# A change to a kernel

A Trainium2 kernel in raw Bass. Each change is traced through the code before it is run; then its result is given, and at the end why.

## The inputs

From the reference program:

~~~python
D_MODEL = 1024
BATCH = 1
SEQ = 256
DEPTH = 2
N_META = 16
BLOCK = 128
PAD = BLOCK - N_META
MLA_HEADS = 8
MLA_NOPE = 64
MLA_ROPE = 32
MLA_QK = MLA_NOPE + MLA_ROPE
MLA_V = 64
Q_LORA = 384
KV_LORA = 256
ROPE_BASE = 10000.0
FOX_HEADS = 8
FOX_DIM = 64
CONV_WIDTH = 3
D_FF = 4 * D_MODEL
EPS = 1e-6
NEG = -1e30
N_EVEN = (DEPTH + 1) // 2
N_ODD = DEPTH // 2
ATTN_SPLITS = (Q_LORA, KV_LORA, MLA_ROPE, FOX_HEADS * FOX_DIM, FOX_HEADS * FOX_DIM, FOX_HEADS * FOX_DIM, FOX_HEADS)
ATTN_IN = Q_LORA + KV_LORA + MLA_ROPE + 3 * FOX_HEADS * FOX_DIM + FOX_HEADS
MIX_OUT = MLA_HEADS * MLA_V + FOX_HEADS * FOX_DIM
N_MIXERS = 2
N_ATTN_LAYERS = (DEPTH + 1) // 2
N_MLSTM_LAYERS = DEPTH // 2
DA_HEADS = 8
DA_HEAD_DIM = 64
DA_V_DIM = 2 * DA_HEAD_DIM
DA_PROJ = 3 * DA_HEADS * 2 * DA_HEAD_DIM
Q_BLOCK = 128
REL_BUCKETS = 32
REL_MAX_DIST = 128
ML_HEADS = 4
ML_V_DIM = D_MODEL // ML_HEADS
ML_QK_DIM = ML_V_DIM // 2
ML_CHUNK = 64
CONV_WIDTH_2 = 4
D_FF_2 = 4 * D_MODEL
def setup_inputs(seed=0):
    out = dict(first_inputs(seed))
    for name, value in second_inputs(seed + 1).items():
        if name != "x":
            out[name + "_2"] = value
    return out
def setup_inputs(seed=0):
    import zlib
    import numpy as np
    out = dict(_drawn_inputs(seed))
    spreads = {}
    factors = {'g_mix': 3.331,
     'g_mlp': 3.057,
     'g_cq': 8.0,
     'g_ckv': 8.0,
     'g_q_mla': 8.0,
     'g_k_mla': 8.0,
     'g_q_fox': 8.0,
     'g_k_fox': 8.0,
     'b_forget': 64.0,
     'attn_lambda_q1_2': 200.0,
     'attn_lambda_k1_2': 3.395,
     'attn_lambda_q2_2': 23.208,
     'mlstm_norm_2': 13.216,
     'mlstm_b_i_2': 200.0,
     'mlstm_conv_b_2': 200.0,
     'mlstm_head_norm_2': 128.321,
     'rel_bias_2': 4.664,
     'attn_norm_2': 8.0,
     'attn_lambda_k2_2': 8.0,
     'attn_subln_2': 8.0,
     'mlp_norm_2': 8.0,
     'mlstm_conv_w_2': 4.613}
    for name, (base, spread) in spreads.items():
        noise = np.random.default_rng([zlib.crc32(name.encode()), seed]).standard_normal(out[name].shape)
        drawn = base * np.exp(spread * noise) if base else spread * noise
        out[name] = __import__('jax').numpy.asarray(drawn.astype(out[name].dtype))
    for name, factor in factors.items():
        out[name] = (out[name] * factor).astype(out[name].dtype)
    return out
~~~

## The kernel

This version passes the check below. Parts that the changes do not touch are left out, as marked.

~~~python
from contextlib import ExitStack
import concourse.bass as bass
from concourse import mybir
F32 = mybir.dt.float32
F32R = mybir.dt.float32r
ALU = mybir.AluOpType
ACT = mybir.ActivationFunctionType
P = 128
D = 1024
KB = D // P
N_META, SEQ = 16, 256
T = N_META + SEQ
HALO = N_META - 2
FF = 4 * D
FB = FF // P
EPS = 1e-6
LAMBDA_INIT = 0.2
NEG = -1e30
EXP_MAX = 88.0
TQ = 96
NT = 3
HEADS = 8
NOPE, ROPE, QK, DV = 64, 32, 96, 64
# ... lines 24 to 30 left out
TS = S // P
BUCKETS = 32
# ... lines 33 to 37 left out
RING = 4
PSR = 4
MISC = 4
def tiles96():
    return [(i * TQ, min(TQ, T - i * TQ)) for i in range(NT)]
# ... lines 43 to 50 left out
def shape_constants():
# ... lines 52 to 60 left out
    onehot = np.zeros((BUCKETS + 1, 3 * P), f)
# ... lines 62 to 105 left out
VEC_A = [("g_mix", 16, P), ("g_mlp", 16, P), ("g_cq", CQB, P), ("g_ckv", CKVB, P), ("conv_w", 24, P),
         ("g_q_mla", 1, QK), ("g_k_mla", 1, QK), ("g_q_fox", 1, FOX), ("g_k_fox", 1, FOX), ("b_forget", 1, HEADS)]
VEC_B = [("attn_norm_2", 8, P), ("attn_subln_2", 1, P), ("mlstm_norm_2", 8, P), ("mlstm_conv_w_2", 32, P),
         ("mlstm_conv_b_2", 8, P), ("mlstm_head_norm_2", 8, P), ("mlp_norm_2", 16, P), ("final_norm_2", 8, P),
         ("mlstm_b_i_2", 1, ML_HEADS), ("mlstm_b_f_2", 1, ML_HEADS)]
def rows_of(vecs):
    at, n = {}, 0
    for name, r, _ in vecs:
        at[name] = n
        n += r
    return at, n
def build(nc, d, out):
    blocks, base = plan()
    n_blocks = len(blocks)
    B = {k: v[0] for k, v in base.items()}
    G = {k: v[1] for k, v in base.items()}
    last_block = {}
    for b, (_, g, _) in enumerate(blocks):
# ... lines 124 to 131 left out
    row_a, na = rows_of(VEC_A)
    row_b, nb = rows_of(VEC_B)
    FULL, HALOED, LAST = (0, T), (HALO, T - HALO), (N_META, S)
# ... lines 135 to 140 left out
    with ExitStack() as ctx:
        def sb(name, shape, dt=F32, at=ctx):
            return at.enter_context(nc.sbuf_tensor(name, shape, dt))
        def sem(name):
            return ctx.enter_context(nc.semaphore(name))
        PS = ctx.enter_context(nc.psum_tensor("PS", [P, 8, 512], F32))
# ... lines 147 to 152 left out
        ident, ones = sb("ident", [P, P]), sb("ones", [P, P])
        vrow_a, vrow_b = sb("vrow_a", [na, P]), sb("vrow_b", [nb, P])
        vec_a, vec_b = sb("vec_a", [P, na]), sb("vec_b", [P, nb])
# ... lines 156 to 160 left out
        lam = sb("lam", [P, 12])
# ... lines 162 to 164 left out
        with ExitStack() as s:
            x_tok, meta_tok = sb("x_tok", [P, TS, D], F32, s), sb("meta_tok", [N_META, D], F32, s)
            onehot, rel = sb("onehot", [BUCKETS + 1, 3 * P], F32, s), sb("rel", [BUCKETS + 1, HEADS], F32, s)
            rel_rows = sb("rel_rows", [HEADS, 3 * P], F32, s)
            lam_in, lam_tmp = sb("lam_in", [P, 4, DV], F32, s), sb("lam_tmp", [P, 2, DV], F32, s)
        with ExitStack() as s:
            qf, kf = sb("qf", [FOX + 2, HEADS, T], F32, s), sb("kf", [FOX + 2, HEADS, T], F32, s)
            qm, km = sb("qm", [QK, HEADS, T], F32, s), sb("km", [QK, HEADS, T], F32, s)
            vT = sb("vT", [P, HEADS, T], F32, s)
            vtok = sb("vtok", [TQ, NT, 2 * HEADS * DV], F32, s)
# ... lines 175 to 220 left out
        Z = {n: sem(n) for n in names}
# ... lines 222 to 245 left out
        def at(buf, n, tok):
            return buf[:, bass.ds(n * T + tok[0], tok[1])]
# ... lines 248 to 251 left out
        def gain(n, k):
            which, col = GAIN[n]
            return (vec_a if which == "a" else vec_b)[:, bass.ds(k + col, 1)]
        def va(name, k=0, lo=0, hi=P):
            return vec_a[lo:hi, row_a[name] + k:row_a[name] + k + 1]
        def vb(name, k=0, lo=0, hi=P):
            return vec_b[lo:hi, row_b[name] + k:row_b[name] + k + 1]
# ... lines 259 to 262 left out
        def bank(stage, o):
            return (O[stage] + o) % PSR
        def norm_id(n):
            return n if n == 0 else n + 2
        N_A = 2 * HEADS * NT
        N_D = HEADS * TS
# ... lines 269 to 275 stand in the diff
        MAP_BANK = ((0, 1), (2, 5))
        D_FLIP_AT = (4, 7)
        D_T_BANK = 3
        O_BANK = (6, 7)
        def fox_rs(c):
# ... lines 281 to 285 left out
        def a_tile(n):
            hd, i = n // NT, n % NT
            t0, rows = tiles96()[i]
            return hd, i, t0, rows, t0 + rows
        @block.sync
        def _(sp):
            def load(g, src, i=0, width=2 * P, kbs=KB):
                if g >= RAW:
                    sp.wait_ge(w_lo, i + (last_block[g - RAW] + 1))
                dst = raw[g % RAW][:, 0:kbs * width].rearrange("p (k c) -> p k c", k=kbs)
                sp.dma_start(dst, src).then_inc(raw_ready[g % RAW], 16)
# ... lines 297 to 299 left out
            def mlp(m):
                with sp.Fori(0, FB // 8) as i:
                    for jj in range(4):
                        load(G[f"up{m}"] + jj, kpn(UPW[m])[:, :, bass.ds(i * D + jj * 2 * P, 2 * P)], i * 8)
                with sp.Fori(0, 2) as i:
# ... lines 305 to 308 left out
            def thirds(stage, w, step=1):
                with sp.Fori(0, 3 // step + step // 2) as i:
                    for jj in range(4):
                        load(G[stage] + jj, kpn(w)[:, :, bass.ds(i * step * D + jj * 2 * P, 2 * P)], i * 8)
            wa = d["w_in_attn"][0]
# ... lines 314 to 319 stand in the diff
                load(G["a_uq"] + n, kpn(d["w_uq"][0])[:, :, n * 2 * QK:(n + 1) * 2 * QK], width=2 * QK, kbs=CQB)
            for n in range(HEADS // 2):
                load(G["a_ukv"] + n, kpn(d["w_ukv"][0])[:, :, n * 2 * P:(n + 1) * 2 * P], kbs=CKVB)
            linear("a_out", d["w_out_attn"][0], range(0, D, 2 * P))
            mlp(0)
# ... lines 325 to 336 left out
            for a in range(TS):
                sp.wait_ge(Z["out_left"], a + 1)
                sp.wait_ge(Z["out_right"], a + 1)
                sp.dma_start(out[0, a * P:(a + 1) * P, :], x_tok[:, a, :]).then_inc(Z["out_sent"], 16)
            sp.wait_ge(Z["out_sent"], 16 * TS)
        @block.scalar
        def _(act):
            A = nc.scalar.activation
            def split_hi(b, i=0, per=8):
                if b >= n_blocks:
                    return
                g = blocks[b][1]
                act.wait_ge(raw_ready[g % RAW], i * (16 * (per // 2 // RAW)) + 16 * (g // RAW + 1))
                if b >= RING:
                    act.wait_ge(w_used, i * per + (b - RING + 1))
                A(part_view(whi, b), raw_view(b), ACT.Copy).then_inc(w_hi, 1)
            def rms(idx, dst, width, count, done, upto):
                act.wait_ge(Z["norm_mm"], idx + 1)
                A(lnv[:, 0:count], PS[:, MISC, 0:count], ACT.Ln, bias=eps[:, 0:1], scale=1.0 / width).then_inc(Z["norm_ln"], 1)
                act.wait_ge(Z["norm_ln"], idx + 1)
                A(dst[:, 0:count], lnv[:, 0:count], ACT.Exp, scale=-0.5).then_inc(done, 1)
                act.wait_ge(done, upto)
            def norm(n, tok):
                rms(norm_id(n), rstd, D, tok[1], Z["rstd_ready"], n + 1)
            def residual(n, k, tok, ready, i=0):
                kk = i * 4 + k
                act.wait_ge(ready[0], i * 4 + ready[1])
                if n < 8:
                    A(at(xh, kk, tok), at(h, kk, tok), ACT.Copy, scale=gain(n, kk)).then_inc(Z["x_hi"], 1)
                if 9 * n + k > 1:
                    act.wait_ge(Z["acc_ready"], i * 4 + (9 * n + k))
                A(sq[:, k % 2, 0:tok[1]], at(h, kk, tok), ACT.Square).then_inc(Z["sq_ready"], 1)
# ... lines 369 to 374 left out
            def mlp(m, tok):
# ... lines 376 to 385 left out
                def down(i):
                    for j in range(16):
                        if j < 15:
                            split_hi(B[dn] + j + RING + (16 * i if m == 3 else 0), 0 if m == 3 else i, 16)
                        if j % 8 >= 6:
                            o = 2 * (j // 8) + j % 8 - 6
                            if m == 3:
                                residual(8, 4 * i + o, tok, (Z["h_ready"], 8 * m + 4 * i + o + 1))
                            else:
                                residual(2 * m + 2, o, tok, (Z["h_ready"], 8 * m + o + 1), i)
                    split_hi(B[dn] + 15 + RING + (16 * i if m == 3 else 0), 0 if m == 3 else i, 16)
                if m == 3:
                    for i in range(2):
                        down(i)
                else:
                    with act.Fori(0, 2) as i:
# ... lines 402 to 419 stand in the diff
            act.dma_start(cos_t[NOPE:QK, :], d["c_cos"]).then_inc(Z["mask_in"], 16)
            act.dma_start(sin_t[NOPE:QK, :], d["c_sin"]).then_inc(Z["mask_in"], 16)
            norm(0, FULL)
            def fox_square(c):
                buf = (qf, kf)[c // 2]
# ... lines 425 to 430 left out
            def fox_rstd(c):
                act.wait_ge(Z["hss"], c + 1)
                A(fox_rs(c), PS[0:FOX, MISC:MISC + 4, 0:T], ACT.Ln, bias=eps[0:FOX, 0:1], scale=1.0 / FOX).then_inc(Z["hln"], 1)
                act.wait_ge(Z["hln"], c + 1)
                A(fox_rs(c), fox_rs(c), ACT.Exp, scale=-0.5).then_inc(Z["hrs"], 1)
            def mla_square(u):
                buf, rows = (qm, QK) if u < HEADS else (km, NOPE)
                if u >= 4:
                    act.wait_ge(Z["m_hnorm"], u - 3)
                A(mla_rs(u)[0:rows, :], buf[0:rows, u % HEADS, :], ACT.Square).then_inc(Z["m_hsq_ready"], 1)
                if rows < QK:
                    A(mla_rs(u)[NOPE:QK, :], kpe[NOPE:QK, 0, :], ACT.Square).then_inc(Z["m_hsq_ready"], 1)
            def mla_rstd(u):
                act.wait_ge(Z["m_hss"], u + 1)
                A(mla_rs(u), PS[0:QK, MISC, 0:T], ACT.Ln, bias=eps[0:QK, 0:1], scale=1.0 / QK).then_inc(Z["m_hln"], 1)
                act.wait_ge(Z["m_hln"], u + 1)
                A(mla_rs(u), mla_rs(u), ACT.Exp, scale=-0.5).then_inc(Z["m_hrs"], 1)
            for j in range(18):
                split_hi(B["a_in"] + j + RING)
                if j < CQB + CKVB:
                    act.wait_ge(psum_read, O["a_in"] + j + 1)
                    g = va("g_cq", j) if j < CQB else va("g_ckv", j - CQB)
                    A(at(yh, j, FULL), cf[:, j, :], ACT.Copy, scale=g).then_inc(Z["c_hi"], 1)
# ... lines 454 to 460 left out
                    if j > 11:
                        fox_rstd((j - 13) // 2)
            split_hi(B["a_flog"] + RING)
            fox_rstd(3)
            act.wait_ge(Z["fg_abs"], 1)
            A(fgate[:, 2, :], fgate[:, 1, :], ACT.Exp, scale=-1.0).then_inc(Z["fg_ln"], 1)
            act.wait_ge(Z["fg_ln"], 1)
            A(fgate[:, 2, :], fgate[:, 2, :], ACT.Ln, bias=1.0).then_inc(Z["fg_ln"], 1)
            for stage in ("a_uq", "a_ukv"):
                for j in range(HEADS // 2):
                    split_hi(B[stage] + j + RING)
            act.wait_ge(Z["fg_rows"], 2)
            act.wait_ge(Z["pool_set"], 2)
            act.dma_start(qf[FOX + 1:FOX + 2, :, :], fgate[:, 3, :]).then_inc(Z["fg_sent"], 16)
            act.dma_start(kf[FOX:FOX + 1, :, :], fgate[:, 2, :]).then_inc(Z["fg_sent"], 16)
            for n in range(2 * NT):
                act.wait_ge(Z["vt_t"], n + 1)
                half, i = n // NT, n % NT
                rows = tiles96()[i][1]
                A(vtok[0:rows, i, half * 512:(half + 1) * 512], PS[0:rows, O_BANK[n % 2], :], ACT.Copy).then_inc(Z["vt_ev"], 1)
            def a_exp(n):
                hd, i, t0, rows, w = a_tile(n)
                act.wait_ge(Z["a_max"], n + 1)
                if n >= 3:
                    act.wait_ge(Z["a_t"], n - 2)
                A(a_e[0:rows, n % 3, 0:w], a_sm[0:rows, n % 2, 0:w], ACT.Exp, bias=a_st[0:rows, 1, n:n + 1], scale=-1.0,
                  accum_out=a_st[0:rows, 2, n:n + 1]).then_inc(Z["a_exp"], 1)
            def a_prob_t(n):
                hd, i, t0, rows, w = a_tile(n)
# ... lines 490 to 492 left out
                src = PS[0:TQ, T_BANK[n % 2], 0:(i + 1) * TQ].rearrange("p (k t) -> p k t", t=TQ)[:, :, 0:rows]
                dst = a_pT[:, n % 2, 0:(i + 1) * TQ].rearrange("p (k t) -> p k t", t=TQ)[:, :, 0:rows]
                A(dst, src, ACT.Copy).then_inc(Z["a_pt"], 1)
            act.wait_ge(Z["pool_set"], 3)
            for n in range(N_A + 3):
# ... lines 498 to 505 left out
                if n >= 3 and (n - 2) % (2 * NT) == 0:
                    p = (n - 2) // (2 * NT) - 1
                    act.wait_ge(Z["a_o"], 2 * NT * (p + 1))
                    A(at(yh, (p + 4) % 8, FULL), PS[:, O_BANK[p % 2], 0:T], ACT.Copy).then_inc(Z["y_hi"], 1)
# ... lines 510 to 512 left out
            for j in range(3 * KB):
                f = j % KB
                split_hi(B["c_in"] + j + RING)
                if KB <= j < 2 * KB:
                    act.wait_ge(psum_read, O["c_in"] + j + 1)
                    A(cy[:, f, :], gg[:, f, 0:S], ACT.Copy, scale=va("conv_w", f)).then_inc(Z["cc_w0"], 1)
                if j >= 2 * KB:
                    act.wait_ge(psum_read, O["c_in"] + j + 1)
                    A(at(yh, f, LAST), cs[:, f % 2, :], ACT.Copy).then_inc(Z["y_hi"], 1)
# ... lines 522 to 528 left out
            for j in range(3 * KB):
                split_hi(B["d_in"] + j + RING)
                if 1 <= j <= 2 * KB:
                    act.wait_ge(psum_read, O["d_in"] + j)
                    A(zb(dzh, j - 1), d_z(j - 1), ACT.Copy).then_inc(Z["d_hi"], 1)
                if j in D_FLIP_AT:
                    half = D_FLIP_AT.index(j)
                    act.wait_ge(Z["d_flip"], half + 1)
                    A(dbias[:, 4 * half:4 * half + 4, :].rearrange("p (b a) s -> p b (a s)", a=2), PS[:, 6:8, :], ACT.Copy)\
                        .then_inc(Z["d_bias"], 1)
            for half in range(2):
                act.wait_ge(Z["d_vt"], half + 1)
                A(dvt[:, :, half * 512:(half + 1) * 512], PS[:, 6:8, :], ACT.Copy).then_inc(Z["d_vtok"], 1)
            def d_exp(n):
# ... lines 543 to 546 left out
                for m in range(2):
                    A(d_e[:, n % 3, m, 0:w], d_sm[:, n % 2, m, 0:w], ACT.Exp, scale=-1.0, bias=d_st[:, 1, 2 * n + m:2 * n + m + 1],
                      accum_out=d_st[:, 2, 2 * n + m:2 * n + m + 1]).then_inc(Z["d_exp"], 1)
            def d_prob_t(n):
# ... lines 551 to 554 left out
                A(d_pT[:, n % 2, 0:w], PS[:, D_T_BANK, 0:w], ACT.Copy).then_inc(Z["d_pt"], 1)
# ... lines 556 to 558 left out
            for n in range(N_D + 7):
# ... lines 560 to 562 left out
                if hd is not None:
# ... lines 564 to 566 left out
                    A(d_sq[:, hd % 2, :], PS[:, O_BANK[hd % 2], 0:S], ACT.Square).then_inc(Z["d_osq"], 1)
# ... lines 568 to 623 left out
            for n in range(-1, ML_HEADS + 3):
# ... lines 625 to 648 left out
                if 0 <= hd < ML_HEADS:
                    act.wait_ge(Z["m_out"], hd + 1)
                    yv = yh[:, 2 * hd * T:(2 * hd + 2) * T].rearrange("p (a t) -> p a t", a=2)[:, :, N_META:T]
                    A(yv, m_h[:, hd % 2, :, :], ACT.Copy).then_inc(Z["y_hi"], 1)
# ... lines 653 to 655 left out
            for a in range(TS):
                act.wait_ge(Z["out_t"], 2 * a + 1)
                A(x_tok[:, a, 0:512], PS[:, 2 * a, :], ACT.Copy).then_inc(Z["out_left"], 1)
        @block.vector
        def _(dve):
            V = nc.vector
            steps = [0]
            def step(ins):
                steps[0] += 1
                ins.then_inc(Z["dve_step"], 1)
                dve.wait_ge(Z["dve_step"], steps[0])
            def mul(o, a, b):
                return V.tensor_tensor(o, a, b, ALU.mult)
            def stt(o, a, s, b, op0, op1):
                return V.scalar_tensor_tensor(out=o, in0=a, scalar=s, in1=b, op0=op0, op1=op1)
            def refine(idx, r, width, count):
                t, r = rstd2[:, 0:count], r[:, 0:count]
                stt(t, PS[:, MISC, 0:count], width * EPS, r, ALU.add, ALU.mult).then_inc(Z["norm_read"], 1)
# ... lines 674 to 677 left out
            def norm(n, tok, squared=False):
                dve.wait_ge(Z["rstd_ready"], n + 1)
                refine(norm_id(n), rstd, D, tok[1])
                if squared:
                    step(mul(rstd2[:, 0:tok[1]], rstd[:, 0:tok[1]], rstd[:, 0:tok[1]]))
            def split_lo(b, i=0, per=8):
# ... lines 684 to 686 left out
                V.tensor_tensor(part_view(wlo, b), raw_view(b), f32(part_view(whi, b)), ALU.subtract).then_inc(w_lo, 1)
# ... lines 688 to 694 left out
            def out_proj(stage, n, tok):
                for j in range(KB):
                    dve.wait_ge(w_used, B[stage] + j + 1)
                    V.tensor_tensor(at(h, j, tok), PS[:, bank(stage, j), 0:tok[1]], at(h, j, tok), ALU.add).then_inc(psum_read, 1)
# ... lines 699 to 702 left out
            def mlp(m, tok):
                up, dn, c0 = f"up{m}", f"dn{m}", FB * m
                with dve.Fori(0, FB // 8) as i:
                    for j in range(8):
# ... lines 707 to 709 left out
                        V.tensor_tensor(hid(hl, i * 8 + j, tok[1]), act_s[:, j % 2, 0:tok[1]],
                                        f32(hid(hh, i * 8 + j, tok[1])), ALU.subtract).then_inc(Z["hid_ready"], 1)
                norm(2 * m + 1, tok, True)
                def down(i):
                    c, r = (i, 0) if m == 3 else (0, i)
                    for j in range(16):
                        o = 4 * c + 2 * (j // 8) + j % 8 - 6
                        if j % 8 >= 6:
                            dve.wait_ge(w_used, r * 16 + (B[dn] + 16 * c + j + 1))
                            mul(tmp[:, o % 2, 0:tok[1]], PS[:, bank(dn, o), 0:tok[1]], rstd2[:, 0:tok[1]]).then_inc(psum_read, 1)
# ... lines 720 to 722 left out
                        if j < 15:
                            split_lo(B[dn] + 16 * c + j + RING, r, 16)
                        if j % 8 >= 6:
                            low_part(2 * m + 2, o, tok, r)
                    split_lo(B[dn] + 16 * c + 15 + RING, r, 16)
# ... lines 728 to 731 left out
                    with dve.Fori(0, 2) as i:
                        down(i)
            V.memset(eps[:, 0:1], EPS).then_inc(Z["const_set"], 1)
            V.memset(eps[:, 1:2], 1e-37).then_inc(Z["const_set"], 1)
            V.memset(ones[:, :], 1.0).then_inc(Z["const_set"], 1)
# ... lines 737 to 769 stand in the diff
            V.tensor_scalar(gqs[0:FOX, 0:1], va("g_q_fox", 0, 0, FOX), float(FOX) ** -0.5, None, ALU.mult)
            step(V.tensor_scalar(gqs[0:QK, 1:2], va("g_q_mla", 0, 0, QK), float(QK) ** -0.5, None, ALU.mult))
            def fox_norm(c):
                buf, g = ((qf, gqs[0:FOX, 0:1]), (kf, va("g_k_fox", 0, 0, FOX)))[c // 2]
                hs = slice(4 * (c % 2), 4 * (c % 2) + 4)
                dve.wait_ge(Z["hrs"], c + 1)
                stt(buf[0:FOX, hs, :], buf[0:FOX, hs, :], g, fox_rs(c), ALU.mult, ALU.mult).then_inc(Z["hnorm"], 1)
            def mla_norm(u):
                buf, g, rows = (qm, gqs[0:QK, 1:2], QK) if u < HEADS else (km, va("g_k_mla", 0, 0, NOPE), NOPE)
                hd = u % HEADS
                dve.wait_ge(Z["m_hrs"], u + 1)
                if rows < QK:
                    mul(km[NOPE:QK, hd, :], kpe[NOPE:QK, 1, :], mla_rs(u)[NOPE:QK, :])
                stt(buf[0:rows, hd, :], buf[0:rows, hd, :], g, mla_rs(u)[0:rows, :], ALU.mult, ALU.mult).then_inc(Z["m_hnorm"], 1)
# ... lines 784 to 786 left out
            for j in range(19):
                bk = bank("a_in", j)
                dve.wait_ge(w_used, B["a_in"] + j + 1)
                if j < CQB + CKVB:
                    mul(cf[:, j, :], PS[:, bk, 0:T], rstd[:, :]).then_inc(psum_read, 1)
                elif j == 5:
                    mul(kpe[NOPE:QK, 0, :], PS[0:ROPE, bk, 0:T], rstd[0:ROPE, :]).then_inc(psum_read, 1)
                elif j < 14:
                    buf, pair = (qf, j - 6) if j < 10 else (kf, j - 10)
                    mul(buf[0:FOX, 2 * pair, :], PS[0:FOX, bk, 0:T], rstd[0:FOX, :])
                    mul(buf[0:FOX, 2 * pair + 1, :], PS[FOX:P, bk, 0:T], rstd[FOX:P, :]).then_inc(psum_read, 1)
                elif j < 18:
                    mul(vT[:, j - 14, :], PS[:, bk, 0:T], rstd[:, :]).then_inc(psum_read, 1)
                else:
                    mul(fgate[:, 0, :], PS[0:HEADS, bk, 0:T], rstd[0:HEADS, :]).then_inc(psum_read, 1)
                split_lo(B["a_in"] + j + RING)
                if j < CQB + CKVB:
                    dve.wait_ge(Z["c_hi"], j + 1)
                    g = va("g_cq", j) if j < CQB else va("g_ckv", j - CQB)
                    stt(at(yl, j, FULL), cf[:, j, :], g, f32(at(yh, j, FULL)), ALU.mult, ALU.subtract).then_inc(Z["c_lo"], 1)
# ... lines 807 to 812 left out
            stt(fgate[:, 1, :], fgate[:, 0, :], -1.0, fgate[:, 0, :], ALU.mult, ALU.max).then_inc(Z["fg_abs"], 1)
            fox_norm(3)
            for hd in range(HEADS):
                dve.wait_ge(w_used, B["a_uq"] + hd // 2 + 1)
                mul(qm[:, hd, :], PS[0:QK, bank("a_uq", hd), 0:T], rs_cq[0:QK, :]).then_inc(psum_read, 1)
# ... lines 818 to 824 left out
            V.tensor_scalar(fgate[:, 2, :], fgate[:, 3, :], -1.0, None, ALU.mult).then_inc(Z["fg_rows"], 1)
            for hd in range(HEADS):
                bk = bank("a_ukv", hd)
                dve.wait_ge(w_used, B["a_ukv"] + hd // 2 + 1)
                mul(km[0:NOPE, hd, :], PS[0:NOPE, bk, 0:T], rs_ckv[0:NOPE, :])
                half = slice(DV * (hd % 2), DV * (hd % 2) + DV)
                mul(vT[half, 4 + hd // 2, :], PS[NOPE:P, bk, 0:T], rs_ckv[NOPE:P, :]).then_inc(psum_read, 1)
# ... lines 832 to 841 left out
            def rope_swap():
                dve.wait_ge(Z["vt_t"], 2 * NT)
                dve.wait_ge(Z["m_hnorm"], HEADS)
                V.stream_shuffle(vT[NOPE:QK, :, :], qm[NOPE:QK, :, :], swap).then_inc(Z["rope_shuffled"], 1)
                dve.wait_ge(Z["rope_shuffled"], 1)
                step(mul(vT[NOPE:QK, :, :], vT[NOPE:QK, :, :], sin_t[NOPE:QK, :].unsqueeze(1).broadcast_to((ROPE, HEADS, T))))
            def rope_sum():
                dve.wait_ge(Z["rope_cos"], 1)
                V.tensor_tensor(qm[NOPE:QK, :, :], qm[NOPE:QK, :, :], vT[NOPE:QK, :, :], ALU.add).then_inc(Z["rope_done"], 1)
            def a_max(n):
                hd, i, t0, rows, w = a_tile(n)
# ... lines 853 to 855 left out
                V.tensor_tensor_reduce(out=a_sm[0:rows, n % 2, 0:w], in0=PS[0:rows, n % 3, 0:w],
                                       in1=amask[0:rows, (NT - 1) * TQ - t0:(NT - 1) * TQ - t0 + w], scale=-1.0, scalar=-3 * NEG,
                                       op0=ALU.add, op1=ALU.min, accum_out=a_st[0:rows, 1, n:n + 1]).then_inc(Z["a_max"], 1)
            def a_prob(n):
                hd, i, t0, rows, w = a_tile(n)
# ... lines 861 to 885 left out
            for j in range(3 * KB):
                f, bk = j % KB, bank("c_in", j)
                dve.wait_ge(w_used, B["c_in"] + j + 1)
                if j < KB:
                    mul(cg[:, f, :], PS[:, bk, 0:wide], rstd2[:, 0:wide]).then_inc(psum_read, 1)
                    split_lo(B["c_in"] + j + RING)
                elif j < 2 * KB:
                    if j == KB:
                        dve.wait_ge(psum_read, O["c_in"] + KB)
                    mul(gg[:, f, :], PS[:, bk, 0:wide], cg[:, f, :]).then_inc(psum_read, 1)
# ... lines 896 to 898 left out
                    stt(cy[:, f, :], gg[:, f, 2:2 + S], va("conv_w", 2 * KB + f), cy[:, f, :], ALU.mult, ALU.add).then_inc(Z["cc_acc"], 1)
                else:
# ... lines 901 to 903 left out
                    mul(cs[:, f % 2, :], PS[:, bk, 0:S], cy[:, f, :]).then_inc(psum_read, 1)
                    split_lo(B["c_in"] + j + RING)
                    dve.wait_ge(Z["y_hi"], 8 + f + 1)
                    V.tensor_tensor(at(yl, f, LAST), cs[:, f % 2, :], f32(at(yh, f, LAST)), ALU.subtract).then_inc(Z["y_ready"], 1)
            out_proj("c_out", 3, LAST)
            mlp(1, LAST)
            norm(4, LAST)
            dve.wait_ge(w_used, B["d_in"])
            for j in range(3 * KB):
                dve.wait_ge(w_used, B["d_in"] + j + 1)
                dst = d_z(j) if j < 2 * KB else zb(dz, j - 2 * KB)
                if 4 <= j < 2 * KB:
                    dve.wait_ge(Z["d_lo"], j - 3)
                mul(dst, PS[:, bank("d_in", j), 0:S], rstd[:, 0:S]).then_inc(psum_read, 1)
                split_lo(B["d_in"] + j + RING)
# ... lines 919 to 924 stand in the diff
                w = P * (i + 1)
                dve.wait_ge(Z["d_s"], n + 1)
                if n >= 2:
                    dve.wait_ge(Z["d_exp"], 2 * (n - 1))
                for m in range(2):
                    ins = V.tensor_tensor_reduce(out=d_sm[:, n % 2, m, 0:w], in0=PS[:, MAP_BANK[m][n % 2], 0:w],
                                                 in1=dbias[:, n // TS, S - w:S], scale=-float(DV) ** -0.5, scalar=-3 * NEG,
                                                 op0=ALU.add, op1=ALU.min, accum_out=d_st[:, 1, 2 * n + m:2 * n + m + 1])
                ins.then_inc(Z["d_max"], 1)
            def d_prob(n):
# ... lines 935 to 940 left out
                mul(d_st[:, 4, pair], d_st[:, 3, pair], lam[:, 9:11]).then_inc(Z["d_prob"], 1)
                dve.wait_ge(Z["d_prob"], 2 * n + 1)
                step(V.tensor_scalar(d_a[:, n % 3, 0:w], d_e[:, n % 3, 0, 0:w], d_st[:, 4, 2 * n:2 * n + 1], None, ALU.mult))
                stt(d_a[:, n % 3, 0:w], d_e[:, n % 3, 1, 0:w], d_st[:, 4, 2 * n + 1:2 * n + 2], d_a[:, n % 3, 0:w],
                    ALU.mult, ALU.add).then_inc(Z["d_prob"], 1)
            dve.wait_ge(Z["d_bias"], 2)
            for n in range(N_D + 8):
# ... lines 948 to 954 left out
                if n >= 9 and (n - 9) % TS == 0 and (n - 9) // TS < HEADS:
                    hd = (n - 9) // TS
                    dve.wait_ge(Z["y_hi"], 16 + hd + 1)
                    V.tensor_tensor(at(yl, hd, LAST), d_o[:, hd % 2, :], f32(at(yh, hd, LAST)), ALU.subtract).then_inc(Z["y_ready"], 1)
# ... lines 959 to 966 left out
            for j in range(M_BLOCKS):
                dve.wait_ge(w_used, B["m_in"] + j + 1)
                if j == M_GATE:
                    gp = PS[:, bank("m_in", j), 0:S]
                    mul(mgate[:, 0, :], gp[0:ML_HEADS, :], rstd[0:ML_HEADS, 0:S])
                    mul(mgate[:, 1, :], gp[32:32 + ML_HEADS, :], rstd[32:32 + ML_HEADS, 0:S]).then_inc(psum_read, 1)
                else:
                    mul(zb(mz, j - (j > M_GATE)), PS[:, bank("m_in", j), 0:S], rstd[:, 0:S]).then_inc(psum_read, 1)
# ... lines 975 to 987 left out
                if j == M_GATE:
# ... lines 989 to 991 left out
                    stt(mgate[:, 2, :], mgate[:, 1, :], -1.0, mgate[:, 1, :], ALU.mult, ALU.max).then_inc(Z["mg_abs"], 1)
                if j == M_GATE + 2:
# ... lines 994 to 1001 left out
                    V.tensor_scalar(mgate[:, 9, :], mgate[:, 6, :], -1.0, None, ALU.mult).then_inc(Z["mg_rows"], 1)
                if j - 2 in CONV_AT:
                    f = CONV_AT[j - 2]
                    dve.wait_ge(Z["mq_log"], 3 * f + 3)
                    stt(zb(mt1, f), zb(mqk, f), 0.0, act_s[:, f % 2, 0:S], ALU.min, ALU.subtract).then_inc(Z["mq_arg"], 1)
# ... lines 1007 to 1073 left out
        def _(pool):
# ... lines 1075 to 1123 left out
            for m in (1, 2, 3):
# ... lines 1125 to 1128 left out
                if m == 2:
                    for f in range(KB + 1):
                        if f % 2:
                            acc_f, z_f = mqk[:, f * S:(f + 1) * S], mz[:, f * S:(f + 1) * S]
                            pool.wait_ge(psum_read, O["m_in"] + f + 1)
                            Gp.tensor_scalar(acc_f, z_f, vb("mlstm_conv_w_2", 3 * KB + f), vb("mlstm_conv_b_2", f),
                                             ALU.mult, ALU.add).then_inc(Z["mq_odd_step"], 1)
# ... lines 1136 to 1143 left out
                        if f >= 1:
                            pool.wait_ge(Z["mq_exp"], f)
                            Gp.tensor_tensor(zb(mqk, f - 1), zb(mqk, f - 1), zb(mt1, f - 1), ALU.mult).then_inc(Z["mq_done"], 1)
# ... lines 1147 to 1154 left out
        def _(pe):
            mm = nc.tensor.matmul
# ... lines 1157 to 1163 left out
            def free_bank(stage, o, i=0):
                if O[stage] + o >= PSR:
                    pe.wait_ge(psum_read, i + (O[stage] + o - PSR + 1))
# ... lines 1167 to 1180 left out
            def norm(n, count, src=None):
                idx = norm_id(n)
                pe.wait_ge(Z["acc_ready"], 9 * n + 9)
                if idx >= 1:
                    pe.wait_ge(Z["norm_read"], idx)
                mm(PS[:, MISC, 0:count], ones[:, :], acc[:, 0:count], start=True, stop=True).then_inc(Z["norm_mm"], 1)
# ... lines 1187 to 1195 left out
            def mlp(m, tok):
# ... lines 1197 to 1200 left out
                norm(2 * m + 1, tok[1])
# ... lines 1202 to 1208 left out
                        pe.wait_ge(Z["hid_ready"], 2 + FB * m + KB * (kc + 1))
                        for k in range(KB):
                            kk = kc * KB + k
                            last = product(b, k, std_cols, hid(hh, kk, tok[1]), hid(hl, kk, tok[1]), PS[:, bank(dn, o), 0:tok[1]],
                                           kk == 0, kk == FB - 1)
                        last.then_inc(w_used, 1)
# ... lines 1215 to 1236 stand in the diff
                    pe.wait_ge(Z["norm_read"], idx)
                    for c in parts:
                        last = mm(PS[:, MISC, 0:T], ones[:, :], n4[:, c, :], start=(c == parts[0]), stop=(c == parts[-1]))
                    last.then_inc(Z["norm_mm"], 1)
                if j >= 12 and j % 2 == 0:
                    c = (j - 12) // 2
                    pe.wait_ge(Z["hsq_ready"], c + 1)
                    if c == 0:
                        pe.wait_ge(Z["norm_read"], 3)
                    else:
                        pe.wait_ge(Z["hln"], c)
                    for hd in range(4):
# ... lines 1249 to 1255 stand in the diff
                    pe.wait_ge(w_lo, b + 1)
                    off = (hd % 2) * width
                    def cols(buf, k):
                        c = k * 2 * width + off
                        return buf[:, c:c + width]
                    for k in range(kbs):
                        last = product(b, k, cols, at(yh, first + k, FULL), at(yl, first + k, FULL),
# ... lines 1263 to 1278 stand in the diff
                if n >= 3:
                    pe.wait_ge(Z["a_max"], n - 2)
                mm(PS[0:rows, n % 3, 0:w], qb[0:k, hd % HEADS, t0:t0 + rows], kb[0:k, hd % HEADS, 0:w], start=True, stop=True)\
                    .then_inc(Z["a_s"], 1)
            def a_transpose(n):
                hd, i, t0, rows, w = a_tile(n)
# ... lines 1285 to 1287 left out
                for k in range(i + 1):
                    last = nc.tensor.transpose(PS[0:TQ, T_BANK[n % 2], k * TQ:k * TQ + rows], a_e[0:rows, n % 3, k * TQ:(k + 1) * TQ],
                                               ident[0:rows, 0:rows])
                last.then_inc(Z["a_t"], 1)
            def a_output(n):
                hd, i, t0, rows, w = a_tile(n)
# ... lines 1294 to 1302 left out
            pe.wait_ge(Z["vt_ev"], 2 * NT)
# ... lines 1304 to 1306 left out
            for n in range(N_A + 2):
# ... lines 1308 to 1315 left out
                if 1 <= n < 2 * HEADS + 1:
# ... lines 1317 to 1320 left out
                    mm(PS[0:QK, MISC, 0:T], ones[0:QK, 0:QK], mla_rs(u), start=True, stop=True).then_inc(Z["m_hss"], 1)
# ... lines 1322 to 1335 left out
            for j in range(3 * KB):
# ... lines 1337 to 1339 left out
                if j + 1 in D_FLIP_AT:
                    half = D_FLIP_AT.index(j + 1)
# ... lines 1342 to 1352 left out
            def d_scores(n):
# ... lines 1354 to 1356 left out
                for m in range(2):
                    rows = slice(DV * m, DV * m + DV)
# ... lines 1359 to 1485 left out
def kernel(**inputs):
# ... lines 1487 to 1490 left out
    def rows(vecs):
# ... lines 1492 to 1512 left out
~~~

## The check

Each version is built for the chip and then run in the instruction-level simulator with its race detector on. The run must end, and the outputs must be finite and agree with the reference within bounds. A version can fail by a data race, a semaphore race, a deadlock, NaN or inf, wrong values, a read of memory that it has not written, or a refusal by the build. The simulator fills memory that was never written with NaN and refuses most reads of bytes that still belong to an earlier tile.

## Change 1, to the kernel above

~~~diff
--- before.py
+++ after.py
@@ -269,7 +269,7 @@
         M_GATE = 2 * KB
         M_BLOCKS = 3 * KB + 1
         CONV_AT = {1 + 5 * f // 2: f for f in range(KB)}
-        LOG_AT = 2 * KB - 2
+        LOG_AT = KB + 3
         og = mz[:, KB * S:2 * KB * S]
         N_PRO = 3
         T_BANK = (3, 5)
@@ -314,6 +314,8 @@
             cols = [0, 2 * P, 4 * P] + [COL_FQ + 2 * P * n for n in range(6)]
             sp.dma_start(x_tok[:, :, :], d["x"][0].rearrange("(a p) n -> p a n", p=P)).then_inc(Z["x_in"], 16)
             sp.dma_start(meta_tok[:, :], d["meta_tokens"]).then_inc(Z["x_in"], 16)
+            sp.dma_start(vrow_a[:, :], d["v_rows_a"]).then_inc(Z["vec_in"], 16)
+            sp.dma_start(vrow_b[:, :], d["v_rows_b"]).then_inc(Z["vec_in"], 16)
             linear("a_in", wa, cols)
             load(G["a_flog"], kpn(wa)[:, :, COL_FLOG:COL_FLOG + HEADS], width=HEADS)
             for n in range(HEADS // 2):
@@ -402,18 +404,16 @@
                         down(i)
             nc.scalar.preload_act_table_set("natural_log_exp_and_others")
             act.dma_start(ident[:, :], d["c_ident"]).then_inc(Z["const_in"], 16)
-            act.dma_start(vrow_a[:, :], d["v_rows_a"]).then_inc(Z["vec_in"], 16)
-            act.dma_start(vrow_b[:, :], d["v_rows_b"]).then_inc(Z["vec_in"], 16)
             act.dma_start(onehot[:, :], d["c_onehot"]).then_inc(Z["rel_in"], 16)
             act.dma_start(rel[0:BUCKETS, :], d["rel_bias_2"]).then_inc(Z["rel_in"], 16)
             for n, name in enumerate(("attn_lambda_q1_2", "attn_lambda_k1_2", "attn_lambda_q2_2", "attn_lambda_k2_2")):
                 act.dma_start(lam_in[:, n, :], bass.AP(d[name].tensor, 0, [[0, P], [1, DV]])).then_inc(Z["lam_in_s"], 16)
+            for k in range(KB):
+                residual(0, k, FULL, (Z["pro_ev"], N_PRO + k + 1))
+                if k < RING:
+                    split_hi(k)
             act.wait_ge(Z["lam_dot"], 2)
             A(lam[:, 2:4], lam[:, 0:2], ACT.Exp).then_inc(Z["lam_exp"], 1)
-            for b in range(RING):
-                split_hi(b)
-            for k in range(KB):
-                residual(0, k, FULL, (Z["pro_ev"], N_PRO + k + 1))
             act.dma_start(rel_dram, rel_rows[:, :]).then_inc(Z["rel_out"], 16)
             act.wait_ge(Z["pro_t"], N_PRO + KB)
             act.dma_start(amask[:, :], d["c_mask"]).then_inc(Z["mask_in"], 16)
@@ -737,33 +737,25 @@
             V.memset(rel[BUCKETS:BUCKETS + 1, :], NEG).then_inc(Z["const_set"], 1)
             for n in range(2):
                 V.memset(tmp[:, n, :], 0.0).then_inc(Z["hid_ready"], 1)
-            dve.wait_ge(Z["lam_in_s"], 64)
-            for n in range(2):
-                V.tensor_tensor_reduce(out=lam_tmp[:, n, :], in0=lam_in[:, 2 * n, :], in1=lam_in[:, 2 * n + 1, :], scale=1.0,
-                                       scalar=0.0, op0=ALU.mult, op1=ALU.add, accum_out=lam[:, n:n + 1]).then_inc(Z["lam_dot"], 1)
-            dve.wait_ge(Z["lam_exp"], 1)
-            step(V.tensor_tensor(lam[:, 4:5], lam[:, 3:4], lam[:, 2:3], ALU.subtract))
-            step(V.tensor_scalar(lam[:, 5:6], lam[:, 4:5], LAMBDA_INIT, None, ALU.subtract))
-            step(stt(lam[:, 8:9], lam[:, 5:6], -1.0, lam[:, 5:6], ALU.mult, ALU.max))
-            step(V.tensor_scalar(lam[:, 8:9], lam[:, 8:9], 1.0, None, ALU.max))
-            step(V.reciprocal(lam[:, 9:10], lam[:, 8:9]))
-            step(mul(lam[:, 10:11], lam[:, 5:6], lam[:, 9:10]))
-            step(mul(lam[:, 11:12], lam[:, 9:10], lam[:, 9:10]))
-            V.tensor_scalar(lam[:, 7:8], lam[:, 11:12], EPS, 1e-37, ALU.mult, ALU.max).then_inc(Z["lam_done"], 1)
             dve.wait_ge(Z["pro_t"], 1)
-            V.tensor_copy(vec_a[:, :], PS[:, 5, 0:na]).then_inc(Z["pro_ev"], 1)
+            V.tensor_copy(vec_a[:, :], PS[:, 0, 0:na]).then_inc(Z["pro_ev"], 1)
             dve.wait_ge(Z["pro_t"], 2)
-            V.tensor_copy(vec_b[:, :], PS[:, 7, 0:nb]).then_inc(Z["pro_ev"], 1)
+            V.tensor_copy(vec_b[:, :], PS[:, 1, 0:nb]).then_inc(Z["pro_ev"], 1)
             dve.wait_ge(Z["pro_t"], 3)
-            V.tensor_scalar(rel_rows[:, :], PS[0:HEADS, 6, 0:3 * P], float(DV) ** 0.5, None, ALU.mult).then_inc(Z["pro_ev"], 1)
+            V.tensor_scalar(rel_rows[:, :], PS[0:HEADS, 2, 0:3 * P], float(DV) ** 0.5, None, ALU.mult).then_inc(Z["pro_ev"], 1)
             for k in range(KB):
                 dve.wait_ge(Z["pro_t"], N_PRO + k + 1)
-                V.tensor_copy(at(h, k, FULL), PS[:, k % 4, 0:T]).then_inc(Z["pro_ev"], 1)
+                V.tensor_copy(at(h, k, FULL), PS[:, 4 + k % 4, 0:T]).then_inc(Z["pro_ev"], 1)
                 if k < RING:
                     split_lo(k)
                 if k >= 1:
                     low_part(0, k - 1, FULL)
             low_part(0, KB - 1, FULL)
+            dve.wait_ge(Z["lam_in_s"], 64)
+            for n in range(2):
+                V.tensor_tensor_reduce(out=lam_tmp[:, n, :], in0=lam_in[:, 2 * n, :], in1=lam_in[:, 2 * n + 1, :], scale=1.0,
+                                       scalar=0.0, op0=ALU.mult, op1=ALU.add, accum_out=lam[:, n:n + 1]).then_inc(Z["lam_dot"], 1)
+            dve.wait_ge(Z["lam_dot"], 2)
             norm(0, FULL)
             dve.wait_ge(Z["pro_t"], N_PRO + KB)
             dve.wait_ge(Z["rel_out"], 16)
@@ -919,6 +911,15 @@
                 if 2 <= j < 2 * KB + 2:
                     dve.wait_ge(Z["d_hi"], j - 1)
                     V.tensor_tensor(zb(dzl, j - 2), d_z(j - 2), f32(zb(dzh, j - 2)), ALU.subtract).then_inc(Z["d_lo"], 1)
+            dve.wait_ge(Z["lam_exp"], 1)
+            step(V.tensor_tensor(lam[:, 4:5], lam[:, 3:4], lam[:, 2:3], ALU.subtract))
+            step(V.tensor_scalar(lam[:, 5:6], lam[:, 4:5], LAMBDA_INIT, None, ALU.subtract))
+            step(stt(lam[:, 8:9], lam[:, 5:6], -1.0, lam[:, 5:6], ALU.mult, ALU.max))
+            step(V.tensor_scalar(lam[:, 8:9], lam[:, 8:9], 1.0, None, ALU.max))
+            step(V.reciprocal(lam[:, 9:10], lam[:, 8:9]))
+            step(mul(lam[:, 10:11], lam[:, 5:6], lam[:, 9:10]))
+            step(mul(lam[:, 11:12], lam[:, 9:10], lam[:, 9:10]))
+            V.tensor_scalar(lam[:, 7:8], lam[:, 11:12], EPS, 1e-37, ALU.mult, ALU.max).then_inc(Z["lam_done"], 1)
             step(V.tensor_scalar(lam[:, 6:7], vb("attn_subln_2"), 1.0 - LAMBDA_INIT, None, ALU.mult))
             def d_max(n):
                 i = n % TS
@@ -1215,22 +1216,23 @@
             pe.wait_ge(Z["const_in"], 16)
             pe.wait_ge(Z["const_set"], 4)
             pe.wait_ge(Z["vec_in"], 32)
-            nc.tensor.transpose(PS[:, 5, 0:na], vrow_a[:, :], ident[0:na, 0:na]).then_inc(Z["pro_t"], 1)
-            nc.tensor.transpose(PS[:, 7, 0:nb], vrow_b[:, :], ident[0:nb, 0:nb]).then_inc(Z["pro_t"], 1)
+            nc.tensor.transpose(PS[:, 0, 0:na], vrow_a[:, :], ident[0:na, 0:na]).then_inc(Z["pro_t"], 1)
+            nc.tensor.transpose(PS[:, 1, 0:nb], vrow_b[:, :], ident[0:nb, 0:nb]).then_inc(Z["pro_t"], 1)
             pe.wait_ge(Z["rel_in"], 32)
-            mm(PS[0:HEADS, 6, 0:3 * P], rel[:, :], onehot[:, :], start=True, stop=True).then_inc(Z["pro_t"], 1)
+            mm(PS[0:HEADS, 2, 0:3 * P], rel[:, :], onehot[:, :], start=True, stop=True).then_inc(Z["pro_t"], 1)
             pe.wait_ge(Z["x_in"], 32)
             for k in range(KB):
                 cols = slice(k * P, (k + 1) * P)
                 if k >= 4:
                     pe.wait_ge(Z["pro_ev"], N_PRO + k - 3)
-                nc.tensor.transpose(PS[:, k % 4, 0:N_META], meta_tok[:, cols], ident[0:N_META, 0:N_META])
+                nc.tensor.transpose(PS[:, 4 + k % 4, 0:N_META], meta_tok[:, cols], ident[0:N_META, 0:N_META])
                 for a in range(TS):
-                    last = nc.tensor.transpose(PS[:, k % 4, N_META + a * P:N_META + (a + 1) * P], x_tok[:, a, cols], ident[:, :])
+                    last = nc.tensor.transpose(PS[:, 4 + k % 4, N_META + a * P:N_META + (a + 1) * P], x_tok[:, a, cols], ident[:, :])
                 last.then_inc(Z["pro_t"], 1)
-            norm(0, T)
             for j in range(19):
                 linear("a_in", j, xh, xl, FULL, x_blocks(0) if j == 0 else None)
+                if j == 1:
+                    norm(0, T)
                 if j in (7, 9):
                     idx, parts = ((1, range(CQB)), (2, range(CQB, CQB + CKVB)))[j // 9]
                     pe.wait_ge(Z["c_sq"], CQB + CKVB)
@@ -1249,7 +1251,19 @@
                         last = mm(PS[0:FOX, MISC + hd, 0:T], ones[0:FOX, 0:FOX], fox_rs(c)[:, hd, :], start=True, stop=True)
                     last.then_inc(Z["hss"], 1)
             pe.wait_ge(Z["c_lo"], CQB + CKVB)
+            def a_values(half):
+                for i, (t0, rows) in enumerate(tiles96()):
+                    n = NT * half + i
+                    if n >= 2:
+                        pe.wait_ge(Z["vt_ev"], n - 1)
+                    for j in range(4):
+                        last = nc.tensor.transpose(PS[0:rows, O_BANK[n % 2], j * P:(j + 1) * P], vT[:, 4 * half + j, t0:t0 + rows],
+                                                   ident[:, :])
+                    last.then_inc(Z["vt_t"], 1)
             for stage, kbs, width, first in (("a_uq", CQB, QK, 0), ("a_ukv", CKVB, P, CQB)):
+                if stage == "a_ukv":
+                    pe.wait_ge(Z["hln"], 4)
+                    a_values(0)
                 for hd in range(HEADS):
                     b = B[stage] + hd // 2
                     free_bank(stage, hd)
@@ -1263,16 +1277,8 @@
                                        PS[0:width, bank(stage, hd), 0:T], k == 0, k == kbs - 1)
                     if hd % 2:
                         last.then_inc(w_used, 1)
-            pe.wait_ge(Z["hln"], 4)
             pe.wait_ge(psum_read, O["a_out"])
-            for n in range(2 * NT):
-                half, i = n // NT, n % NT
-                t0, rows = tiles96()[i]
-                if n >= 2:
-                    pe.wait_ge(Z["vt_ev"], n - 1)
-                for j in range(4):
-                    last = nc.tensor.transpose(PS[0:rows, O_BANK[n % 2], j * P:(j + 1) * P], vT[:, 4 * half + j, t0:t0 + rows], ident[:, :])
-                last.then_inc(Z["vt_t"], 1)
+            a_values(1)
             def a_scores(n):
                 hd, i, t0, rows, w = a_tile(n)
                 qb, kb, k = (qf, kf, FOX + 2) if hd < HEADS else (qm, km, QK)
~~~

### Trace

1. Hunks in order.
 - `LOG_AT` goes from 14 to 11.
 - sp issues the two `vrow` DMAs (`vec_in`); act no longer does.
 - act: `residual(0, k)` with `split_hi(k)` now comes before the `lam_dot` wait and the lam exp.
 - dve prologue: vectors use banks 0, 1, 2 and x uses banks 4..7. The lam reductions follow `low_part`, with a `lam_dot` wait.
 - dve: the lam chain moves behind the `d_in` loop.
 - pe prologue: same bank swap, and `norm(0, T)` moves behind `linear` j == 1.
 - pe: a new `a_values(half)`, with half 0 before `a_ukv` and half 1 after it. Touched: `vT`, banks 6 and 7, `vt_t`, `vt_ev`.

2. `LOG_AT`: its use lies in lines left out, so nothing can be concluded about it.

3. vrow DMAs: both increment `vec_in` by 16, and pe waits `pe.wait_ge(Z["vec_in"], 32)`, the full count of both. The Trainium skill's DMA page says only the full count shows that the data has landed; 32 is that. The queue change is harmless.

4. Does the act interleave form a cycle with dve? Trip k=0: act waits `pro_ev` 4, which dve's copy gives before `split_lo(0)`; act then does `split_hi(0)`, which `split_lo(0)` needs. Trip k=2: `residual` waits `acc_ready` 2, and dve's `split_lo(2)` sits behind act's `split_hi(2)`. By then dve has issued `low_part(0, 0)`. The condition `9 * n + k > 1` and the total of `9 * n + 9` fit one initial increment and eight additions, so 2 would mean that the first addition is done. The producers are left out, but this reading gives no cycle. k=7 has no split and waits `pro_ev` 11.

5. lam on act: `lam_dot` 2 comes from dve after its last `low_part`, which depends only on residuals already issued. `rel_dram` is sent after `pro_ev` 11, which covers `rel_rows` (`pro_ev` 3). No cycle is visible.

6. `lam_in` and `lam_tmp` belong to an inner `ExitStack`, whose space is reused by `qf`, `kf` and others. Act's mask DMAs follow its `lam_dot` wait, and dve's own later writes follow its own. Pool writes something for `pool_set`, but its lines are left out, so whether it could overtake the reductions stays open.

7. PSUM in the prologue: `linear` j=0 writes bank 0, which held `vec_a`. At k=7 pe waited `pro_ev >= N_PRO + 7 - 3 = 7`, beyond the three evacuations, so banks 0..2 are free. `norm(0)` writes bank 4 after `acc_ready` 9, which rests on all squares and therefore on all eight copies. dve evacuates j=0 only after `norm(0)`, and pe reaches that after j=1. `free_bank` does not block j=0 or 1 if `a_in` starts the numbering, as `bank` and the block order suggest. This closes.

8. The lam chain in `d_in`: `dve.wait_ge(Z["lam_exp"], 1)` orders act's write, and each `step` waits for itself. `steps` counts in emission order, so a move keeps it consistent. No `lam_done` waiter is printed.

9. `a_values(0)`, operands: `vT` slots 0..3 are written at a_in j=14..17. `free_bank("a_uq", 7)` waits `psum_read` for item `O["a_uq"] + 3`, past all of a_in's 19, so the slots are written. Banks 6 and 7 were used by the fox sums; `pe.wait_ge(Z["hln"], 4)` shows act has read the last one. The data and the banks are in order.

10. `a_values(0)`, semaphores. With NT = 3, n runs 0, 1, 2.
 - n=0: no wait, bank 6, `vt_t` becomes 1.
 - n=1: no wait, bank 7, `vt_t` becomes 2.
 - n=2: `if n >= 2: pe.wait_ge(Z["vt_ev"], n - 1)`, so pe waits `vt_ev >= 1`.
 At this point pe has not begun `a_ukv`, and `w_used` stands at `B["a_ukv"]`: the four a_uq increments are in (`if hd % 2: last.then_inc(w_used, 1)`), and no a_ukv one is.

11. Who gives `vt_ev` 1? Act's unchanged loop `for n in range(2 * NT)`, whose copy from `O_BANK[n % 2]` ends in `.then_inc(Z["vt_ev"], 1)`. In act's program order it comes behind `for stage in ("a_uq", "a_ukv"): for j in range(HEADS // 2): split_hi(B[stage] + j + RING)`.
 - a_uq, j=0..3: each waits `w_used >= B["a_uq"] + j + 1`, at most `B["a_ukv"]`, which pe has given.
 - a_ukv, j=0: b = `B["a_ukv"] + 4`, and `act.wait_ge(w_used, i * per + (b - RING + 1))` with i=0 asks for `w_used >= B["a_ukv"] + 1`.
 That increment belongs to hd=1 of a_ukv on pe.

12. Could act skip that wait? `if b >= n_blocks: return` does not apply, since a_out, the mlps and later stages follow. Could another engine supply `vt_ev`? Pe's later `pe.wait_ge(Z["vt_ev"], 2 * NT)` asks for six, exactly what act's loop of six gives. Could pe leave earlier? The engine waits in its own stream, and hd=1 of a_ukv is issued after `a_values(0)` returns. So act waits for pe's a_ukv matmul, and pe waits for act's first `vt_ev`. Before the change the transposes followed all of a_ukv, so `w_used` reached `B["a_ukv"] + 4` first; the cycle is new.

13. The rest: `a_values(1)` waits `vt_ev` 2, 3, 4 for n=3, 4, 5, but is never reached. dve stops in a_ukv at `w_used`, and sp stops behind it.

14. Weighing: the pool overlap of step 6 is only possible and rests on lines not visible. The cycle of steps 10 to 12 holds on every schedule and involves printed waits only. The forecast is that the run stops with pe at `vt_ev >= 1` and act at `w_used >= B["a_ukv"] + 1`: a deadlock.

Verdict before the run: it deadlocks (chance of passing: 3 in 100).

### Result

The version deadlocked.

~~~text
DeadlockException: Deadlock detected!
simulate(): machine quiescent with 26 timeline(s) still parked — deadlock:
  core 0 I-14842: parked on SemWait { wait: SyncWait { sync_type: semaphore, id: 105, ant_name: Some("w_lo"), wait_mode: sem_ge_reg, wait_value: None, wait_reg: Some("SP_tmp_103") }, receive_overhead_ns: 0 }
  core 0 I-3945: parked on SemWait { wait: SyncWait { sync_type: semaphore, id: 106, ant_name: Some("w_used"), wait_mode: sem_ge_imm, wait_value: Some(24), wait_reg: None }, receive_overhead_ns: 7 }
  core 0 I-6859: parked on SemWait { wait: SyncWait { sync_type: semaphore, id: 161, ant_name: Some("rope_shuffled"), wait_mode: sem_ge_imm, wait_value: Some(1), wait_reg: None }, receive_overhead_ns: 8 }
[cut]
~~~

## Trying a fix

Steps 10 to 12 found this cycle. With 18 `a_in` blocks and one `a_flog`, `B["a_ukv"]` is 23, so the message's `w_used` 24 is act's `B["a_ukv"] + 1`; dve's first `a_ukv` wait has the same number. The message is cut before any `vt_ev` wait. Act must copy half 0 before splitting for `a_ukv`.

~~~diff
--- before.py
+++ after.py
@@ -467,5 +467,12 @@
             act.wait_ge(Z["fg_ln"], 1)
             A(fgate[:, 2, :], fgate[:, 2, :], ACT.Ln, bias=1.0).then_inc(Z["fg_ln"], 1)
+            def copy_values(half):
+                for i, (_, rows) in enumerate(tiles96()):
+                    n = NT * half + i
+                    act.wait_ge(Z["vt_t"], n + 1)
+                    A(vtok[0:rows, i, half * 512:(half + 1) * 512], PS[0:rows, O_BANK[n % 2], :], ACT.Copy).then_inc(Z["vt_ev"], 1)
             for stage in ("a_uq", "a_ukv"):
+                if stage == "a_ukv":
+                    copy_values(0)
                 for j in range(HEADS // 2):
                     split_hi(B[stage] + j + RING)
@@ -474,9 +481,5 @@
             act.dma_start(qf[FOX + 1:FOX + 2, :, :], fgate[:, 3, :]).then_inc(Z["fg_sent"], 16)
             act.dma_start(kf[FOX:FOX + 1, :, :], fgate[:, 2, :]).then_inc(Z["fg_sent"], 16)
-            for n in range(2 * NT):
-                act.wait_ge(Z["vt_t"], n + 1)
-                half, i = n // NT, n % NT
-                rows = tiles96()[i][1]
-                A(vtok[0:rows, i, half * 512:(half + 1) * 512], PS[0:rows, O_BANK[n % 2], :], ACT.Copy).then_inc(Z["vt_ev"], 1)
+            copy_values(1)
             def a_exp(n):
                 hd, i, t0, rows, w = a_tile(n)
~~~

Act's four `a_uq` splits need only `w_used` up to 23, so it reaches the first three copies and gives `vt_ev` 1 to 3 before asking for 24. Pe then finishes half 0 and starts `a_ukv`. The total stays six. Two risks remain: `vtok` is now written before act's `pool_set` wait, and the aliasing of `lam_in` with `kf` from step 6 may have been hidden. Neither looks likely, so a pass is expected. Chance of passing: 84 in 100.

The patched version passed the check.

The run confirms that the cycle is gone and that no other fault failed the check, though the patched version was not run on a chip. The patch cures the fault and keeps `a_values(0)` ahead of a_ukv. "Act must copy half 0" asks too much: `pe` needs only `vt_ev` >= 1 there, so the n=0 copy would do. That `B["a_ukv"]` is 23 rests on the left-out `plan()`; the printed split indices support it.

## Why change 1 failed

Each engine runs its own stream in order, so an increment placed behind a wait that is never met never happens; this comes from the code. Before the change all the `vT` transposes followed a_ukv on `pe`, so the matmuls that `act`'s a_uq and a_ukv splits wait for were issued before `pe` first waited for `vt_ev`. A chip would hang too (not run): the Trainium skill's page on hangs lists unsatisfiable semaphore waits.

The trace in hindsight. The trace's forecast of a deadlock was right, and steps 10 to 12 decided it and hold.

Step 2 stayed open on left-out lines. Step 4 rested on a guess about the `acc_ready` producers, step 5 on unseen `low_part`, and step 7 on the start of the numbering, which the split indices support.

The patched version keeps the `LOG_AT` value, the interleaved splits, the moved lam work and the swapped banks. The check found no fault in them together, the possible pool overlap of step 6 included; that settles nothing for a chip.

To carry over. When one engine's half of a semaphore handshake is moved ahead of a stage, find where the partner engine gives the increments that the moved half waits for and list every wait in front of them; if one needs that stage's own progress, the two engines deadlock.
